# A change to a kernel

A Trainium2 kernel in raw Bass. Each change is traced through the code before it is run; then its result is given, and at the end why.

## The inputs

From the reference program:

~~~python
D_MODEL = 1024
BATCH = 1
SEQ = 256
DEPTH = 2
DEC_BATCH = 8
DEC_SEQ = 1
PAST_LEN = 2048
PAGE_SIZE = 128
N_EVEN = (DEPTH + 1) // 2
N_ODD = DEPTH // 2
MIX_WIDTH = D_MODEL
HG_HEADS = 4
HG_DK = 128
HG_DV = MIX_WIDTH // 2 // HG_HEADS
GLA_HEADS = 4
GLA_DV = MIX_WIDTH // 2 // GLA_HEADS
GLA_DK = GLA_DV // 2
GLA_RANK = 16
GLA_GATE_NORM = 16.0
ML_HEADS = 4
ML_DV = MIX_WIDTH // ML_HEADS
ML_DK = ML_DV // 2
CONV_W = 4
ML_QK = 2 * ML_HEADS * ML_DK
D_FF_DENSE = 2816
D_FF_EXPERT = 3584
N_EXPERTS = 8
TOP_K = 2
CHUNK = 64
EPS = 1e-5
ALPHA = (2.0 * DEPTH) ** 0.25
BETA = (8.0 * DEPTH) ** -0.25
EVEN_WIDTHS = (HG_HEADS * HG_DK, HG_HEADS * HG_DK, HG_HEADS * HG_DV, HG_HEADS * HG_DV,
               GLA_HEADS * GLA_DK, GLA_HEADS * GLA_DK, GLA_HEADS * GLA_DV, GLA_HEADS * GLA_DV,
               GLA_RANK)
EVEN_IN = (2 * HG_HEADS * HG_DK + 2 * HG_HEADS * HG_DV + 2 * GLA_HEADS * GLA_DK
           + 2 * GLA_HEADS * GLA_DV + GLA_RANK)
F32 = jnp.float32
~~~

The reference program's inputs, by name, type and shape:

~~~text
x_prompt: float32 [1, 256, 1024]
x_sample: float32 [8, 1, 1024]
state_hgrn: float32 [1, 8, 4, 128, 128]
state_gla: float32 [1, 8, 4, 64, 128]
state_mlstm_C: float32 [1, 8, 4, 128, 256]
state_mlstm_n: float32 [1, 8, 4, 128]
state_mlstm_m: float32 [1, 8, 4]
state_mlstm_conv: float32 [1, 8, 3, 1024]
w_in_even: float32 [1, 1024, 3600]
hg_lower_bounds: float32 [2, 512]
w_gk: float32 [1, 16, 256]
b_gk: float32 [1, 256]
gn_hg: float32 [1, 128]
gn_gla: float32 [1, 128]
w_out_even: float32 [1, 1024, 1024]
w1_dense: float32 [1, 1024, 2816]
w3_dense: float32 [1, 1024, 2816]
w2_dense: float32 [1, 2816, 1024]
w_in_odd: float32 [1, 1024, 3080]
b_gate_odd: float32 [1, 8]
conv_w: float32 [1, 4, 1024]
conv_b: float32 [1, 1024]
hn_w: float32 [1, 1024]
w_out_odd: float32 [1, 1024, 1024]
w_router: float32 [1, 1024, 8]
w1_moe: float32 [1, 8, 1024, 3584]
w3_moe: float32 [1, 8, 1024, 3584]
w2_moe: float32 [1, 8, 3584, 1024]
ln1_g: float32 [2, 1024]
ln1_b: float32 [2, 1024]
ln2_g: float32 [2, 1024]
ln2_b: float32 [2, 1024]
~~~

## The kernel

This version passes the check below. Parts that the changes do not touch are left out, as marked.

~~~python
import concourse.bass as bass
from concourse import mybir
from contextlib import ExitStack
import numpy as np
F32 = mybir.dt.float32
F32R = mybir.dt.float32r
I32 = mybir.dt.int32
U32 = mybir.dt.uint32
ALU = mybir.AluOpType
ACT = mybir.ActivationFunctionType
AX = mybir.AxisListType
P = 128
D = 1024
KD = D // P
NP_ = 256
NS = 8
N = NP_ + NS
# ... lines 18 to 35 left out
FE = 3584 // P
CAP = P
MAXPASS = -(-N // CAP)
TT = [(0, P), (P, P), (2 * P, NS)]
RING = 4
BLK = 512
NBLK = FE * P // BLK
GPJ = 3 * FE
NSPLIT = 4
W13_AT, W2_AT, ORDER = [], [], []
for _b in range(NBLK + 1):
    if _b < NBLK:
        W13_AT.append(len(ORDER))
        ORDER += [(_w, _b, _k) for _k in range(KD // 2) for _w in ("w1", "w3")]
    if _b > 0:
        W2_AT.append(len(ORDER))
        ORDER += [("w2", _b - 1, _f) for _f in range(BLK // P)]
assert len(ORDER) == GPJ
SILU_AT = {W13_AT[_b] + (11 if _b < NBLK - 1 else 10): _b for _b in range(NBLK)}
TURNED_AT = {(W13_AT[_b + 1] + 3 if _b < NBLK - 1 else W2_AT[_b - 1] + 1) + NSPLIT: _b for _b in range(NBLK)}
# ... lines 56 to 61 stand in the diff
STATE = 8256
SBUF_TOP, SBUF_LOW = 229344, 4224
ARENA_AT = SBUF_TOP - 4 * ARENA
SLOT = 3072
IN0 = [*range(0, 4), *range(20, 24), *range(4, 8), 16, 17, *range(24, 28), 18, 19, *range(12, 16), *range(8, 12)]
HF, GK, HI, GV, HQ, GQ, HGATE, GGATE = (0, 16, 20, 24, 4, 18, 8, 12)
# ... lines 68 to 80 left out
for _n, _w in [("lb0", HG), ("lb1", HG), ("bgk", GPAIR), ("gn_hg", 1), ("gn_gla", 1)] + [(v, KD) for v in LN_VECS] + [
        ("convb", KD), ("hn", KD)] + [(f"convw{j}", KD) for j in range(4)]:
    VEC[_n] = (_at, _at + _w)
# ... lines 84 to 86 left out
for _n, _w in [("ident", P), ("ones", P), ("causal64", CH), ("neg", P), ("before", P), ("iota", P), ("valid", 1),
               ("eps", 1), ("one", 1)]:
    CON[_n] = (_at, _at + _w)
    _at += _w
NCON = _at
def bc(ap, shape):
    return ap.to_broadcast(list(shape))
def decoder_step(nc, A):
    ctx = ExitStack()
    with ctx:
        filled = [SBUF_LOW]
        def sb(name, shape, dt=F32):
            filled[0] += -(-int(np.prod(shape[1:])) * 4 // 32) * 32
            assert filled[0] <= ARENA_AT, (name, filled[0], ARENA_AT)
            return ctx.enter_context(nc.sbuf_tensor(name, shape, dt))
        def in_arena(name, shape, dt, col):
            assert col + int(np.prod(shape[1:])) <= ARENA
            return nc.alloc_sbuf_tensor_at(name, shape, dt, offset=ARENA_AT + 4 * col)
        def sem(name):
            return ctx.enter_context(nc.semaphore(name))
        ring = sb("ring", [P, RING, SLOT])
        con = sb("con", [P, NCON])
        whi, wlo = sb("whi", [P, NSPLIT, D], F32R), sb("wlo", [P, NSPLIT, D], F32R)
        high, low = sb("high", [P, KD * N], F32R), sb("low", [P, KD * N], F32R)
        Xh, Xl = (t[:, :].rearrange("p (k n) -> p k n", k=KD) for t in (high, low))
        xgh, xgl = (t[:, 0:KD * CAP].rearrange("p (k n) -> p k n", k=KD) for t in (high, low))
        hTh, hTl = (t[:, KD * CAP:KD * CAP + 2 * BLK].rearrange("p (b f n) -> p b f n", b=2, f=4) for t in (high, low))
        vec = sb("vec", [P, NVEC])
        wgr = sb("wgr", [P, KD, RANK])
        wgate = sb("wgate", [P, KD, 2 * MH])
        wrout = sb("wrout", [P, KD, NE])
        wgk = sb("wgk", [RANK, GPAIR * P])
        bgate = sb("bgate", [MH, 2])
        m0 = sb("m0", [MH, NS])
        X = sb("X", [P, KD, N])
        R = sb("R", [P, KD, N])
        SQ = sb("SQ", [P, KD, N])
        state = in_arena("state", [P, STATE], F32, ARENA - STATE)
        arena = in_arena("arena", [P, ARENA], F32, 0)
        nm = sb("nm", [P, N])
        part = sb("part", [P, P])
        lbt = sb("lbt", [P, 3, HG])
        bank = [ctx.enter_context(nc.psum_tensor(f"bank{b}", [P, 512], F32))[:, :] for b in range(8)]
# ... lines 130 to 136 left out
        ident, ones = con_("ident"), con_("ones")
        eps, one = con_("eps"), con_("one")
        cur = [0]
# ... lines 140 to 176 left out
        yh0 = in_arena("yh0", [P, KD * N], F32R, YH_AT)
        yl0 = in_arena("yl0", [P, KD * N], F32R, ARENA - STATE + 6144)
# ... lines 179 to 185 left out
        cur[0] = 0
        hT = region(FD * N).rearrange("p (f n) -> p f n", f=FD)
        sil = region(2 * N).rearrange("p (a n) -> p a n", a=2)
        cur[0] = 0
# ... lines 190 to 194 left out
        vrow1 = ucsg[0:NS, 0:D]
# ... lines 196 to 199 left out
        vtokf = region(2 * D)
# ... lines 201 to 205 left out
        DK_AT = cur[0] - 2 * (384 + 384 + 256)
        vb1 = [qkf[:, 0:D], qkf[:, D:2 * D], vtokf[:, 0:D], vtokf[:, D:2 * D], arena[:, DK_AT:DK_AT + D],
               arena[:, DK_AT + D:DK_AT + 2 * D], ogf[:, 0:D], ogf[:, D:2 * D]]
# ... lines 209 to 226 left out
        assert cur[0] <= TOKENS_AT, cur[0]
# ... lines 228 to 230 left out
        h1 = R
        cur[0] = 0
        xtok = region(3 * D).rearrange("p (t n) -> p t n", t=3)
        sE = region(BLK)
        hb = region(BLK)
        xrow = region(D)
# ... lines 237 to 239 left out
        slot = region(2)
# ... lines 241 to 250 left out
        NJ = MAXPASS * NE
        jrank = region(3 * NJ).rearrange("p (t j) -> p t j", t=3)
        jgate = region(3 * NJ).rearrange("p (t j) -> p t j", t=3)
        crank = region(3)
# ... lines 255 to 264 stand in the diff
        slot_loaded = [sem(f"slot_loaded{i}") for i in range(RING)]
        high_ready, low_ready = sem("high_ready"), sem("low_ready")
        xh_ready, xl_ready = sem("xh_ready"), sem("xl_ready")
        x_loaded, small_loaded, scan_mask_loaded = [sem(f"x_loaded{i}") for i in range(2)], sem("small_loaded"), sem("scan_mask_loaded")
# ... lines 269 to 283 left out
        r_ready, centred, sq_ready, rstd_ready, scaled, x_ready = (sem("r_ready"), sem("centred"), sem("sq_ready"),
# ... lines 285 to 301 left out
        xtok_ready, route1, route2, sel_ready, more_ready = (sem("xtok_ready"), sem("route1"), sem("route2"),
                                                             sem("sel_ready"), sem("more_ready"))
        racc_ready = sem("racc_ready")
# ... lines 305 to 310 stand in the diff
        silE_ready, hb_ready, t_psum, hTh_ready, hT_ready = (sem("silE_ready"), sem("hb_ready"), sem("t_psum"),
                                                             sem("hTh_ready"), sem("hT_ready"))
        y_psum, yh_ready, yl_ready = sem("y_psum"), sem("yh_ready"), sem("yl_ready")
        lgT_ready, gt_ready, sc_psum, sc_added = sem("lgT_ready"), sem("gt_ready"), sem("sc_psum"), sem("sc_added")
# ... lines 315 to 330 left out
        LS = {(n, i): s for s, (n, i, _) in enumerate(loads)}
# ... lines 332 to 346 left out
        behind1 = {3: ["gg"], 5: [("vt1", 0)], 7: ["acol", "fw", ("bc", 0), ("bc", 1)], 8: [("kt1", 0), ("sc1", 0)],
                   9: [("kt1", 1), ("sc1", 1), ("ns", 0), ("vt1", 1)], 10: [("en", 0), ("num", 0), ("den", 0)], 11: [("C", 0), ("ns", 1)],
                   12: [("en", 1), ("num", 1), ("den", 1)], 13: [("hm", 0), ("bc", 2), ("tns", 0)],
                   14: [("kt1", 2), ("sc1", 2), ("C", 1)], 15: [("vt1", 2), ("ns", 2), ("hv", 0)],
                   16: [("en", 2), ("num", 2), ("den", 2)], 17: [("bc", 3), ("kt1", 3), ("sc1", 3), ("hm", 1)],
# ... lines 352 to 358 left out
        J = {n: i for i, n in enumerate(jobs)}
# ... lines 360 to 364 left out
        tiles += [(LS[("w13", f)], i, (n, f)) for f in range(FD) for i, n in enumerate(("h1", "h3"))]
# ... lines 366 to 368 left out
        tiles += [(LS[("w_in1", l[0])], m, ("y", i)) for l in IN1_LOADS for m, i in enumerate(l)]
# ... lines 370 to 372 left out
        last_tile = {load: n for n, (load, _, _) in enumerate(tiles)}
        SQ_ORDER = [[2, 3, 0, 1, 4, 5, 6, 7], [2, 3, 4, 0, 1, 5, 6, 7], [2, 3, 0, 1, 4, 5, 6, 7]]
        def squares_at(n, k):
            return KD * n + SQ_ORDER[n].index(k) + 1
        def shift_bank(n):
            return bank[J[("mix", n, 1)] % 8]
        SCALE_PARTS = [(0, 1), (1, 2), (2, 4), (4, 6), (6, 8)]
        def scaled_at(n, k):
            return len(SCALE_PARTS) * n + [i for i, (a, b) in enumerate(SCALE_PARTS) if a <= k < b][0] + 1
        def wait_slot_used(eng, load):
            eng.wait_ge(low_ready, last_tile[load] + 1)
        def wait_tile_used(eng, g):
# ... lines 385 to 387 left out
            elif name[1] < FD - 2:
# ... lines 389 to 414 left out
            def start(self, ins):
                ins.then_inc(self.s, 1)
                self.n += 1
# ... lines 418 to 421 left out
        def _(sp):
# ... lines 423 to 433 left out
            sp.dma_start(ring[:, 0, 0:D], A["w_in0"][IN0[0]]).then_inc(first_tile_loaded, 16)
            sp.dma_start(ring[:, 0, D:2 * D], A["w_in0"][IN0[1]]).then_inc(slot_loaded[0], 16)
# ... lines 436 to 446 left out
            def expert(job, row0, first=False):
                for f in range(FE):
                    if first and f < RING:
                        wait_slot_used(sp, NL + f - RING)
                    else:
                        sp.wait_ge(wlo_ready, job * GPJ + 3 * (f - RING + 1))
# ... lines 453 to 465 left out
        def _(pe):
# ... lines 467 to 502 left out
            def projection_by_inputs(first, last, stage):
                outs = [job(tiles[g][2])[:, 0:N] for g in range(first, last)]
                pe.wait_ge(low_ready, last)
# ... lines 506 to 524 left out
            spin_on_tile(bank[0][:, 0:N], 24, NSPLIT - 1).then_inc(spun, 1)
# ... lines 526 to 552 left out
            def turned_values(m):
                last = (HI if m < 2 else GV) + 2 * (m % 2) + 1
                wait_taken(pe, ("z", last))
# ... lines 556 to 566 left out
            def scores(part, pair):
                out = job((part, pair))
                j0, j1 = (0, HG) if part == "sch" else (HG, KT)
                first = heads_of(j0)[0]
# ... lines 571 to 594 left out
            def outputs(part, c):
                lo, a = CH * (c % 2), c // 2
                j0, j1 = (0, HG) if part == "oh" else (HG, KT)
                first = heads_of(j0)[0]
# ... lines 599 to 719 left out
            def shift_sum(n):
                pe.wait_ge(part_ready, 2)
                wait_taken(pe, ("mix", n, 1))
                for k in range(2):
                    pe.wait_ge(r_ready, KD * n + k + 1)
                    mm = pe.matmul(shift_bank(n)[:, 0:N], part[:], R[:, k, :], start=(k == 0), stop=(k == 1))
                mm.then_inc(shift_ready, 1)
            def centred_sum(n, k):
                pe.wait_ge(r_ready, KD * n + k + 1)
# ... lines 729 to 739 left out
            def out_projection(first, stage, n):
                if n == 2:
                    pe.wait_ge(low_ready, first + 1)
# ... lines 743 to 768 left out
            def layernorm():
                for k in range(KD):
                    pe.wait_ge(r_ready, KD * 3 + k + 1)
# ... lines 772 to 848 left out
            def key_scores(h):
                pe.wait_ge(qk_ready, max(QK1.index(h), QK1.index(MH + h)) + 1)
# ... lines 851 to 921 left out
            pe.wait_ge(qk_ready, max(QK1.index(h) for h in range(MH)) + 1)
# ... lines 923 to 986 left out
            def turned_tokens(t):
                t0, n = TT[t]
                for a in range(2):
                    out = job(("xt", t, a))
                    for i in range(4):
                        mm = pe.transpose(out[0:n, i * P:(i + 1) * P], X[:, 4 * a + i, t0:t0 + n], ident)
# ... lines 993 to 996 left out
            for t, (t0, n) in enumerate(TT):
                mm = pe.transpose(out[0:n, t * NE:(t + 1) * NE], logitsT[:, t0:t0 + n], ident[0:NE, 0:NE])
# ... lines 999 to 1013 left out
            def pick(j, b=SLOT_BANK):
                pe.wait_ge(g_ready, j + 1)
                for t, (_, n) in enumerate(TT):
                    mm = pe.matmul(bank[b][:, 0:2], G[0:n, t, :], picked[0:n, t, :], start=(t == 0), stop=(t == 2))
                mm.then_inc(slot_psum, 1)
            def gather_first():
                pe.wait_ge(g_ready, 1)
                pe.wait_ge(xtok_ready, 6)
                for k in range(KD):
                    for t, (_, n) in enumerate(TT):
                        mm = pe.matmul(bank[GATHER_BANK[k // 4]][:, (k % 4) * P:(k % 4 + 1) * P], xtok[0:n, t, k * P:(k + 1) * P],
# ... lines 1025 to 1027 left out
            def gather(j):
                pe.wait_ge(row_loaded, j * 16)
                for k in range(KD):
                    mm = pe.transpose(bank[GATHER_BANK[k // 4]][:, (k % 4) * P:(k % 4 + 1) * P], xrow[:, k * P:(k + 1) * P], ident)
                    if k % 4 == 3:
                        mm.then_inc(xg_psum, 1)
            def granule(j, g):
                pe.wait_ge(wlo_ready, j * GPJ + (g + 1))
# ... lines 1036 to 1043 stand in the diff
                        wh, wl = granule(j, g)
                        for kk in range(2):
                            k = 2 * kp + kk
                            c = slice(kk * BLK, (kk + 1) * BLK)
                            mm = split_product(bank[2 * (b % 2) + i], xgh[:, k, :], xgl[:, k, :], wh[:, c], wl[:, c],
# ... lines 1049 to 1052 left out
            def turn(j, b):
                pe.wait_ge(hb_ready, j * NBLK + (b + 1))
                for i in range(4):
                    mm = pe.transpose(bank[TURN_BANK][:, i * P:(i + 1) * P], hb[:, i * P:(i + 1) * P], ident)
                mm.then_inc(t_psum, 1)
# ... lines 1058 to 1065 stand in the diff
                    wh, wl = granule(j, W2_AT[b] + f)
                    c = slice(a * BLK, (a + 1) * BLK)
                    mm = split_product(bank[4 + a], hTh[:, b % 2, f, :], hTl[:, b % 2, f, :], wh[:, c], wl[:, c],
                                       b == 0 and f == 0, last and f == 3)
                    if a == 1:
# ... lines 1071 to 1090 stand in the diff
            def expert(j, last=False):
                hidden(j, 0, 1)
                for b in range(1, NBLK):
# ... lines 1094 to 1101 stand in the diff
                if not last:
                    gather(j + 1)
# ... lines 1104 to 1110 stand in the diff
            for b in range(8):
                wait_bank(b)
            spin(bank[spare_bank][:, 0:N], 6, Xh[:, 0, 0:P], Xh[:, 1, :])
            gather_first()
# ... lines 1115 to 1122 left out
            expert(more * NE + (NE - 1), last=True)
            layernorm()
        @block.scalar
        def _(act):
            own = Own(act, act_own)
            A_ = nc.scalar.activation
            def round_input(src, k, to=Xh):
                A_(to[:, k, :], src[:, k, :], ACT.Copy).then_inc(xh_ready, 1)
            def round_tile(g):
# ... lines 1132 to 1140 left out
                A_(whi[:, g % NSPLIT, :], ring[:, load % RING, part * D:(part + 1) * D], ACT.Copy).then_inc(high_ready, 1)
# ... lines 1142 to 1153 left out
            for h in range(HG):
# ... lines 1155 to 1157 left out
                if h == 0:
                    take("gr", gr_sb, ACT.Copy, rows=RANK).then_inc(freed("gr"), 1)
# ... lines 1160 to 1168 left out
            def take_values(s):
                i = IN0[s]
                take(("z", i), v0[:, i - HI, :], ACT.Copy).then_inc(freed(("z", i)), 1)
            def take_turned_values(m):
                take(("vt", m), vtok0[:, 2 * m:2 * m + 2].rearrange("p j a n -> p (j a n)"), ACT.Copy, n=512)\
# ... lines 1174 to 1177 left out
            def take_outputs(part, c):
                h0 = 0 if part == "oh" else HG
                A_(o0[:, h0:h0 + 4, c * CH:(c + 1) * CH], see(act, (part, c))[:, 0:4 * CH].rearrange("p (h t) -> p h t", h=4),
                   ACT.Copy).then_inc(freed((part, c)), 1)
            def take_query(j):
                z = see(act, ("z", GQ + j))
                for i in range(2):
                    r = slice(GLA_DK * i, GLA_DK * (i + 1))
                    own.start(A_(q0[r, HG + 2 * j + i, :], z[r, 0:N], ACT.Copy, scale=GLA_SCALE))
                own.wait()
                act.nop().then_inc(freed(("z", GQ + j)), 1)
            def take_sample_values(m):
                take(("vst", m), vrow[:, m * 512:(m + 1) * 512], ACT.Copy, n=512, rows=NS).then_inc(freed(("vst", m)), 1)
# ... lines 1191 to 1222 left out
            take(("z", GK), k0[:, HG, :], ACT.Copy).then_inc(freed(("z", GK)), 1)
            round_tile(13 + NSPLIT)
            take(("z", GK + 1), k0[:, HG + 1, :], ACT.Copy).then_inc(freed(("z", GK + 1)), 1)
            round_tile(14 + NSPLIT)
            take_values(14)
            take(("osh", 0), osh[:, 0:512], ACT.Copy, n=512).then_inc(freed(("osh", 0)), 1)
# ... lines 1229 to 1231 left out
            take(("osh", 1), osh[:, 512:1024], ACT.Copy, n=512).then_inc(freed(("osh", 1)), 1)
# ... lines 1233 to 1254 left out
            take("osg", osg, ACT.Copy, n=512).then_inc(freed("osg"), 1)
# ... lines 1256 to 1288 left out
            def square(n, k):
                if k < 2:
                    act.wait_ge(shifted, n + 1)
                else:
                    act.wait_ge(r_ready, KD * n + k + 1)
                A_(SQ[:, k, :], R[:, k, :], ACT.Square).then_inc(sq_ready, 1)
            def deviation(n):
                see(act, ("mean", n))
                act.wait_ge(sqsum_ready, n + 1)
                A_(SQ[:, 2, :], bank[J[("mean", n)] % 8][:, 0:N], ACT.Square, scale=1.0 / D).then_inc(meansq_ready, 1)
# ... lines 1299 to 1301 left out
            def gained(n, k):
                act.wait_ge(scaled, scaled_at(n, k))
                gain, shift = vec_(LN_OF[n][0], k), vec_(LN_OF[n][1], k)
                if n < 2:
                    A_(Xh[:, k, :], R[:, k, :], ACT.Identity, scale=gain, bias=shift).then_inc(xh_ready, 1)
                A_(X[:, k, :], R[:, k, :], ACT.Identity, scale=gain, bias=shift).then_inc(x_ready, 1)
# ... lines 1308 to 1325 left out
            def round_hidden(f):
# ... lines 1327 to 1331 left out
                A_(hidden_parts(f)[0], hT[:, f, :], ACT.Copy).then_inc(hh_ready, 1)
# ... lines 1333 to 1357 left out
            def tap(i):
# ... lines 1359 to 1363 left out
                A_(tail[:, i, :], z[:, NP_ - 3:NP_], ACT.Copy).then_inc(tap_ready, 1)
                A_(us[:, i, 3, :], z[:, NP_:N], ACT.Copy).then_inc(tap_ready, 1)
# ... lines 1366 to 1373 left out
            def take_values1(i):
                take(("y", V1 + i), v1[:, i, :], ACT.Copy).then_inc(freed(("y", V1 + i)), 1)
# ... lines 1376 to 1387 left out
            def decays1(h):
# ... lines 1389 to 1396 left out
                act.nop().then_inc(freed(("bc", h)), 1)
# ... lines 1398 to 1408 left out
            def take_state_products(p):
                if p >= 2:
                    act.wait_ge(psum_ready, J[("tns", p - 2)] + 1)
                take(("ns", p), nsb[:, p % 2, :], ACT.Copy, n=512).then_inc(freed(("ns", p)), 1)
# ... lines 1413 to 1549 left out
            def round_granule(j, g, first=False):
# ... lines 1551 to 1553 left out
                if not first:
                    act.wait_ge(granule_used, j * GPJ + (g + 1))
                A_(whi[:, g % NSPLIT, :], ring[:, s % RING, (g % 3) * D:(g % 3 + 1) * D], ACT.Copy).then_inc(whi_ready, 1)
            take("lgT", logitsT, ACT.Copy, rows=NE).then_inc(lgT_ready, 1)
# ... lines 1558 to 1561 left out
            for t, (t0, n) in enumerate(TT):
                for a in range(2):
                    take(("xt", t, a), xtok[0:n, t, a * 512:(a + 1) * 512], ACT.Copy, n=512, rows=n).then_inc(xtok_ready, 1)
# ... lines 1565 to 1567 left out
                act.dma_start(xrows[t0:t0 + n], xtok[0:n, t, :]).then_inc(rows_stored, 16)
# ... lines 1569 to 1572 left out
            for g in range(NSPLIT):
                round_granule(0, g, first=True)
            def take_gathered(j):
                for a in range(2):
                    act.wait_ge(xg_psum, j * 2 + (a + 1))
                    A_(xgh[:, 4 * a:4 * a + 4, :].rearrange("p k n -> p (k n)"), bank[GATHER_BANK[a]], ACT.Copy)\
                        .then_inc(xgh_ready, 1)
            def expert(j, last=False):
                nc.scalar.preload_act_table_set("silu_and_others")
                for g in range(AHEAD, GPJ):
                    round_granule(j, g)
                    if g in SILU_AT:
                        b = SILU_AT[g]
                        act.wait_ge(granule_used, j * GPJ + (W13_AT[b] + 8 + NSPLIT))
                        A_(sE, bank[2 * (b % 2)], ACT.Silu).then_inc(silE_ready, 1)
                    if g in TURNED_AT:
                        b = TURNED_AT[g]
                        act.wait_ge(t_psum, j * NBLK + (b + 1))
                        A_(hTh[:, b % 2].rearrange("p f n -> p (f n)"), bank[TURN_BANK], ACT.Copy).then_inc(hTh_ready, 1)
                if not last:
# ... lines 1593 to 1605 stand in the diff
            act.wait_ge(more_ready, 1)
            more = act.value_load(nmore[0:1, 0:1], min_val=0, max_val=MAXPASS - 1)
            with act.Fori(0, more * NE + (NE - 1)) as j:
                expert(j)
            expert(more * NE + (NE - 1), last=True)
            for k in range(KD):
                if k % 2 == 0:
                    act.wait_ge(centred, k // 2 + 1)
                A_(SQ[:, k, :], R[:, k, :], ACT.Square).then_inc(sq_ready, 1)
            nc.scalar.preload_act_table_set("natural_log_exp_and_others")
            act.wait_ge(psum_ready, NJOB + 2)
            own.settle(A_(nm[:], bank[1][:, 0:N], ACT.Ln, scale=1.0 / D, bias=eps))
            A_(nm[:], nm[:], ACT.Exp, scale=-0.5).then_inc(rstd_ready, 1)
            for k in range(KD):
                act.wait_ge(scaled, len(SCALE_PARTS) * 3 + k + 1)
                A_(X[:, k, :], R[:, k, :], ACT.Identity, bias=vec_(LN_OF[3][1], k)).then_inc(x_ready, 1)
        @block.vector
        def _(dve):
            own = Own(dve, dve_own)
            V = nc.vector
            def rest_of_input(src, k, stage):
                dve.wait_ge(xh_ready, KD * stage + (OUT0_ORDER.index(k) if stage == 1 else k) + 1)
                hi, lo = Xin[stage]
                V.tensor_tensor(lo[:, k, :], src[:, k, :], hi[:, k, :].bitcast(F32), ALU.subtract).then_inc(xl_ready, 1)
            def rest_of_tiles(first, last):
                for g in range(first, last):
                    load, part, _ = tiles[g]
                    dve.wait_ge(high_ready, g + 1)
                    V.tensor_tensor(wlo[:, g % NSPLIT, :], ring[:, load % RING, part * D:(part + 1) * D],
# ... lines 1635 to 1648 left out
            def distances(j0, j1):
# ... lines 1650 to 1653 left out
                V.tensor_tensor(chunks(g0)[:, j0:j1], bb, bc(bb[:, :, :, mid:mid + 1], [P, nj, NC, CH]), ALU.subtract)\
# ... lines 1655 to 1658 left out
            def scaled_keys_h():
# ... lines 1660 to 1662 left out
                V.tensor_tensor(ks[:, 0:HG, :], k0[:, 0:HG, NP_:N], bc(lbt[:, 2, :].unsqueeze(2), [P, HG, NS]), ALU.mult)\
# ... lines 1664 to 1675 left out
            def scaled_query(j):
# ... lines 1677 to 1680 left out
                own.settle(V.tensor_tensor(prod[:, h0:h0 + n, :], q0[:, h0:h0 + n, NP_:N], bc(ks[:, j:j + 1, :], [P, n, NS]),
                                           ALU.mult))
                V.tensor_tensor(q0[:, h0:h0 + n, :], q0[:, h0:h0 + n, :], bc(eq0[:, j:j + 1, :], [P, n, N]), ALU.mult)\
# ... lines 1684 to 1701 left out
            def probabilities(part, pair):
                h0 = 0 if part == "sch" else HG
                V.tensor_tensor(prob0[:, pair, h0:h0 + 4, :], see(dve, (part, pair))[:, 0:4 * CH].rearrange("p (h n) -> p h n", h=4),
                                bc(con_("causal64").unsqueeze(1), [P, 4, CH]), ALU.mult).then_inc(freed((part, pair)), 1)
# ... lines 1706 to 1818 left out
            def residual(n, k):
                V.scalar_tensor_tensor(out=R[:, k, :], in0=X[:, k, :], scalar=ALPHA, in1=see(dve, ("mix", n, k))[:, 0:N],
                                       op0=ALU.mult, op1=ALU.add).then_inc(r_ready, 1)
                dve.wait_ge(r_ready, KD * n + k + 1)
# ... lines 1823 to 1828 left out
            def centred_residual(n, k):
                dve.wait_ge(based, 3 * n + k // 2)
                V.tensor_tensor(R[:, k, :], R[:, k, :], see(dve, ("mix", n, k))[:, 0:N], ALU.add).then_inc(r_ready, 1)
                dve.wait_ge(r_ready, KD * n + k + 1)
# ... lines 1833 to 1847 left out
            def sum_to_fifth(n):
                dve.wait_ge(r_ready, KD * n + 6)
                own.settle(V.tensor_tensor(SQ[:, 6:8, :], R[:, 2:4, :], R[:, 4:6, :], ALU.add))
                own.settle(V.tensor_tensor(SQ[:, 7, :], SQ[:, 6, :], SQ[:, 7, :], ALU.add))
            def sum_to_sixth(n):
                dve.wait_ge(r_ready, KD * n + 7)
                V.tensor_tensor(SQ[:, 7, :], SQ[:, 7, :], R[:, 6, :], ALU.add).then_inc(dsum_ready, 1)
            def less_mean(n, k):
                return V.tensor_tensor(R[:, k:k + 2, :], R[:, k:k + 2, :], bc(SQ[:, 3, :].unsqueeze(1), [P, 2, N]), ALU.subtract)
            def scale(n, part):
                a, b = SCALE_PARTS[part]
                V.tensor_tensor(R[:, a:b, :], R[:, a:b, :], bc(nm[:].unsqueeze(1), [P, b - a, N]), ALU.mult).then_inc(scaled, 1)
# ... lines 1860 to 1941 left out
            for f in range(FD - 2):
                if f < 3:
                    sample_state(FD - 1 + f)
                if f == 3:
                    for t0, n in TT:
                        V.tensor_scalar(tokens[:, t0:t0 + n], con_("iota")[:, 0:n], float(t0 - N), None, ALU.add).then_inc(token_ready, 1)
# ... lines 1948 to 2212 left out
            def rest_of_granule(j, g):
                s = NL + g // 3
                dve.wait_ge(whi_ready, j * GPJ + (g + 1))
                V.tensor_tensor(wlo[:, g % NSPLIT, :], ring[:, s % RING, (g % 3) * D:(g % 3 + 1) * D],
                                whi[:, g % NSPLIT, :].bitcast(F32), ALU.subtract).then_inc(wlo_ready, 1)
# ... lines 2218 to 2220 left out
            for t, (t0, n) in enumerate(TT):
                own.start(V.tensor_scalar(picked[:, t, 0:1], token[:, 0:1], float(t0 - N), None, ALU.add))
# ... lines 2223 to 2236 left out
            io = bc(con_("iota")[:, 0:NE].unsqueeze(1), [P, 3, NE])
            own.start(V.tensor_tensor(oh, io, bc(ixf[:, :, 0:1], [P, 3, NE]), ALU.is_equal))
            own.start(V.tensor_tensor(oh2, io, bc(ixf[:, :, 1:2], [P, 3, NE]), ALU.is_equal))
# ... lines 2240 to 2246 left out
            own.start(V.tensor_tensor(gat, oh, bc(w12[:, 1, :].unsqueeze(2), [P, 3, NE]), ALU.mult))
            own.settle(V.tensor_tensor(w12[:, 2, :], w12[:, 0, :], w12[:, 1, :], ALU.mult))
            own.settle(V.tensor_tensor(oh2, oh2, bc(w12[:, 2, :].unsqueeze(2), [P, 3, NE]), ALU.mult))
# ... lines 2250 to 2259 left out
            for t in range(3):
                V.tensor_scalar(G[:, t, :], con_("iota"), crank[:, t:t + 1], None, ALU.is_equal).then_inc(gathered, 1)
# ... lines 2262 to 2268 left out
            def selection(j):
                V.tensor_copy(crank.unsqueeze(2), jrank[:, :, bass.ds(j, 1)]).then_inc(racc_ready, 1)
                V.tensor_copy(picked[:, :, 1:2], jgate[:, :, bass.ds(j, 1)]).then_inc(racc_ready, 1)
                dve.wait_ge(racc_ready, j * 2 + 2)
                for t in range(3):
                    V.tensor_scalar(G[:, t, :], con_("iota"), crank[:, t:t + 1], None, ALU.is_equal).then_inc(gathered, 1)
                dve.wait_ge(gathered, j * 3 + 3)
            def row_numbers(j, b=SLOT_BANK):
                dve.wait_ge(slot_psum, j + 1)
                V.tensor_copy(slotn, bank[b][:, 0:2]).then_inc(slot_ready, 1)
                V.tensor_scalar(row_at[:], bank[b][:, 0:1], float(N), None, ALU.add).then_inc(row_ready, 1)
            def slots(j):
# ... lines 2281 to 2287 stand in the diff
                    V.tensor_tensor(xgl[:, 4 * a:4 * a + 4, :].rearrange("p k n -> p (k n)"), bank[GATHER_BANK[a]],
# ... lines 2289 to 2296 stand in the diff
            V.tensor_copy(nmore[:], mcnt[0:1, 3:4]).then_inc(more_ready, 1)
            for g in range(NSPLIT):
                rest_of_granule(0, g)
            split_gathered(0)
            row_numbers(0, FIRST_SLOT_BANK)
            own.settle(V.tensor_scalar(R[:], X[:], ALPHA, None, ALU.mult))
            for g in range(NSPLIT, AHEAD):
                rest_of_granule(0, g)
# ... lines 2305 to 2315 stand in the diff
                        b = SILU_AT[g]
                        dve.wait_ge(silE_ready, j * NBLK + (b + 1))
                        V.scalar_tensor_tensor(out=hb, in0=sE, scalar=slot[:, 1:2], in1=bank[2 * (b % 2) + 1],
                                               op0=ALU.mult, op1=ALU.mult).then_inc(hb_ready, 1)
                    if g in TURNED_AT:
                        b = TURNED_AT[g]
                        dve.wait_ge(hTh_ready, j * NBLK + (b + 1))
# ... lines 2323 to 2329 stand in the diff
                        row_numbers(j + 1)
                if not last:
# ... lines 2332 to 2347 stand in the diff
            dve.wait_ge(r_ready, 4 * KD)
            dve.wait_ge(psum_ready, NJOB + 1)
            for i in range(KD // 2):
                pair = R[:, 2 * i:2 * i + 2, :]
                V.scalar_tensor_tensor(out=pair, in0=bc(bank[0][:, 0:N].unsqueeze(1), [P, 2, N]), scalar=-1.0 / D, in1=pair,
# ... lines 2353 to 2355 left out
            for k in range(KD):
                V.scalar_tensor_tensor(out=R[:, k, :], in0=R[:, k, :], scalar=vec_(LN_OF[3][0], k), in1=nm[:],
# ... lines 2358 to 2361 left out
        def _(pool):
# ... lines 2363 to 2371 left out
            Pv.iota(token[:, 0:1], [[0, 1]], base=0, channel_multiplier=1).then_inc(token_ready, 1)
            pool.wait_ge(small_loaded, 16 * 8)
            pool.dma_start(xrows[N:N + 1].rearrange("o (a n) -> o a n", a=KD), bc(con_("neg")[0:1].unsqueeze(1), [1, KD, P]))\
                .then_inc(zero_stored, 16)
# ... lines 2376 to 2382 left out
            wide = vrows[:, HG * P:D].rearrange("b (j i n) -> b j i n", j=GPAIR, i=2)
            pool.dma_start(vb[:, :, 0:HG, :].rearrange("p b j n -> p b (j n)"), bc(vrows[:, 0:HG * P].unsqueeze(0), [P, NS, HG * P]))\
                .then_inc(vb_loaded, 16)
            for i in range(2):
                r = slice(GLA_DK * i, GLA_DK * (i + 1))
                for j in range(GPAIR):
# ... lines 2389 to 2394 stand in the diff
                pool.dma_start(A["o_convs"], us[:, :, 1:4, :].rearrange("p j r b -> p j (r b)")).then_inc(stored1, 16)
                pool.wait_ge(rows_ready, 1)
                pool.dma_start(A["o_m"], rows[:, 4, NP_ - 1:N]).then_inc(stored1, 16)
# ... lines 2398 to 2405 left out
            for b in range(NS):
# ... lines 2407 to 2412 left out
                pool.dma_start(vb1[b], bc(vrows[b:b + 1], [P, D])).then_inc(vb1_loaded[b], 16)
            pool.wait_ge(cnew_ready, NS)
            pool.dma_start(A["o_Cs"], state[:, 0:8192]).then_inc(stored, 16)
            def fetch_rows():
                pool.indirect_dma_start(xrow, None, xrows, bass.IndirectOffsetOnAxis(ap=row_at[:, 0:1], axis=0))\
                    .then_inc(row_loaded, 16)
            pool.wait_ge(zero_stored, 16)
            pool.wait_ge(rows_stored, 16 * 3)
            pool.wait_ge(more_ready, 1)
            more = pool.value_load(nmore[0:1, 0:1], min_val=0, max_val=MAXPASS - 1)
            with pool.Fori(1, more * NE + NE) as j:
                pool.wait_ge(row_ready, j + 1)
# ... lines 2425 to 2430 stand in the diff
            wait_layer1_stored(pool)
            pool.wait_ge(stored, 16 * 2)
_OUT = {
# ... lines 2434 to 2442 left out
def _constants():
    p = np.arange(P)[:, None]
    f = np.arange(P)[None, :]
    parts = {
        "ident": (p == f), "ones": np.ones((P, P)), "causal64": (p % CH <= f[:, :CH]),
# ... lines 2448 to 2455 left out
def _layout(i):
# ... lines 2457 to 2468 left out
    a["w2"] = i["w2_dense"][0].reshape(FD, P, D)
    w = i["w_in_odd"][0]
    a["w_in1"] = _tiles(w[:, :3 * D])
    a["w_gate"] = w[:, 3 * D:].reshape(KD, P, 2 * MH).transpose(1, 0, 2)
    a["w_out1"] = _tiles(i["w_out_odd"][0])
    a["w_router"] = i["w_router"][0].reshape(KD, P, NE).transpose(1, 0, 2)
    def up(w):
        return w.reshape(NE, KD // 2, 2, P, NBLK, BLK).transpose(0, 4, 1, 3, 2, 5).reshape(NE, NBLK, KD // 2, P, D)
    parts = {"w1": up(i["w1_moe"][0]), "w3": up(i["w3_moe"][0]), "w2": i["w2_moe"][0].reshape(NE, NBLK, BLK // P, P, D)}
    moe = np.empty((NE, FE, P, 3, D), np.float32)
    for g, (name, b, c) in enumerate(ORDER):
        moe[:, g // 3, :, g % 3] = parts[name][:, b, c]
    a["w_moe"] = moe.reshape(NE * FE, P, 3 * D)
# ... lines 2482 to 2499 left out
def kernel(**inputs):
# ... lines 2501 to 2504 left out
    A = {n: nc.dram_tensor(f"in_{n}", t.shape, mybir.dt.from_np(t.dtype), kind="ExternalInput").ap()
# ... lines 2506 to 2528 left out
~~~

## The check

Each version is built for the chip and then run in the instruction-level simulator with its race detector on. The run must end, and the outputs must be finite and agree with the reference within bounds. A version can fail by a data race, a semaphore race, a deadlock, NaN or inf, wrong values, a read of memory that it has not written, or a refusal by the build. The simulator fills memory that was never written with NaN and refuses most reads of bytes that still belong to an earlier tile.

## Change 1, to the kernel above

~~~diff
--- before.py
+++ after.py
@@ -56,6 +56,8 @@
 TURN_BANK, SLOT_BANK, FIRST_SLOT_BANK = 6, 7, 5
 GATHER_BANK = [7, 2]
 SCATTER_BANK = [6, 7, 3, 2, 4, 5, 6, 7]
+SUM_BANK, SUM_AT = 7, [2, 3, 4, 5]
+SUM_ADDED_AT = {(W13_AT[_b + 1] if _i else W2_AT[_b - 1]) + NSPLIT - 1: 2 * _n + _i for _n, _b in enumerate(SUM_AT) for _i in range(2)}
 SELECT_AT, PICK_AT = 28, 56
 AHEAD = 8
 ARENA = 23376
@@ -255,10 +257,14 @@
         mcnt = region(4)
         yh = in_arena("yh", [P, D], F32R, -(-cur[0] // 8) * 8)
         yl = in_arena("yl", [P, D], F32R, -(-cur[0] // 8) * 8 + D)
+        yrow = in_arena("yrow", [P, D], F32, -(-cur[0] // 8) * 8 + 2 * D + N)
         GT = in_arena("GT", [P, N], F32R, -(-cur[0] // 8) * 8 + 2 * D)
         tokens = in_arena("tokens", [P, N], F32, TOKENS_AT)
         token = sb("token", [P, 1], I32)
         row_at = sb("row_at", [P, 1], I32)
+        sum_at = sb("sum_at", [P, 1], I32)
+        free_row = sb("free_row", [P, 2])
+        ysum = nc.dram_tensor("ysum", (N + P, D), F32).ap()
         xrows = nc.dram_tensor("xrows", (N + 1, D), F32).ap()
         idx = sb("idx", [P, 3, 8], U32)
         nmore = sb("nmore", [1, 1], I32)
@@ -305,6 +311,7 @@
         token_ready, slot_psum, slot_ready = sem("token_ready"), sem("slot_psum"), sem("slot_ready")
         row_ready, rows_stored, zero_stored, row_clear, row_loaded = (sem("row_ready"), sem("rows_stored"), sem("zero_stored"),
                                                                       sem("row_clear"), sem("row_loaded"))
+        sum_at_ready, y_added = sem("sum_at_ready"), sem("y_added")
         g_ready, xg_psum, gathered, xgh_ready, xgl_ready = (sem("g_ready"), sem("xg_psum"), sem("gathered"),
                                                             sem("xgh_ready"), sem("xgl_ready"))
         granule_used, whi_ready, wlo_ready = sem("granule_used"), sem("whi_ready"), sem("wlo_ready")
@@ -1036,8 +1043,6 @@
                 return whi[:, g % NSPLIT, :], wlo[:, g % NSPLIT, :]
             def hidden(j, b, first=0, last=KD // 2):
                 g0_ = W13_AT[b]
-                if b == 1:
-                    pe.wait_ge(sc_added, j * KD + 1)
                 for kp in range(first, last):
                     for i in range(2):
                         g = g0_ + 2 * kp + i
@@ -1058,8 +1063,8 @@
             def down(j, b, first=0, end=8):
                 if first == 0:
                     pe.wait_ge(hT_ready, j * NBLK + (b + 1))
-                if b == 0:
-                    pe.wait_ge(yl_ready, j * 2 + 1)
+                if b == 0 and first == 0:
+                    pe.wait_ge(yh_ready, j * 2 + 1)
                 last = b == NBLK - 1
                 for step in range(first, end):
                     f, a = step // 2, step % 2
@@ -1071,20 +1076,26 @@
                         mm.then_inc(granule_used, 1)
                     elif last and f == 3:
                         mm.then_inc(y_psum, 1)
-            def scatter(j, last):
+            def scatter(j):
                 for k in range(KD):
                     if k % 4 == 0:
-                        pe.wait_ge(yl_ready, j * 2 + (k // 4 + 2))
+                        pe.wait_ge(yl_ready, k // 4 + 1)
                     if k == 0:
-                        pe.wait_ge(gt_ready, j + 1)
-                    if k >= 6 and last:
+                        pe.wait_ge(gt_ready, 1)
+                    if k >= 6:
                         pe.wait_ge(r_ready, 3 * KD + (k - 5))
-                    elif k >= 6:
-                        pe.wait_ge(sc_added, j * KD + (k - 4))
                     out, y = bank[SCATTER_BANK[k]][:, 0:N], slice(k * P, (k + 1) * P)
                     pe.matmul(out, yh[:, y], GT[:], start=True, stop=False)
                     mm = pe.matmul(out, yl[:, y], GT[:], start=False, stop=True)
                     mm.then_inc(sc_psum, 1)
+            def turned_sum(j, k):
+                if k == 0:
+                    pe.wait_ge(y_added, j * 16 + 48)
+                else:
+                    pe.wait_ge(sc_added, k)
+                for t, (t0, n) in enumerate(TT):
+                    mm = pe.transpose(bank[SUM_BANK][:, t0:t0 + n], xtok[0:n, t, k * P:(k + 1) * P], ident[0:n, 0:n])
+                mm.then_inc(sc_psum, 1)
             def begin(j):
                 pe.wait_ge(xgl_ready, j * 2 + 3)
                 hidden(j, 0, 0, 1)
@@ -1094,8 +1105,12 @@
                     if W13_AT[b] > SELECT_AT + NSPLIT >= W13_AT[b - 1] and not last:
                         pick(j + 1)
                     hidden(j, b)
+                    if last and b in SUM_AT:
+                        turned_sum(j, 2 * SUM_AT.index(b))
                     if b < NBLK - 1:
                         down(j, b - 1)
+                    if last and b in SUM_AT:
+                        turned_sum(j, 2 * SUM_AT.index(b) + 1)
                 down(j, NBLK - 2, 0, 4)
                 turn(j, NBLK - 1)
                 down(j, NBLK - 2, 4, 8)
@@ -1104,7 +1119,8 @@
                 down(j, NBLK - 1)
                 if not last:
                     begin(j + 1)
-                scatter(j, last)
+                else:
+                    scatter(j)
             spare_bank = J[("xt", 0, 0)] % 8
             wait_bank(spare_bank)
             spin(bank[spare_bank][:, 0:N], 10, Xh[:, 0, 0:P], Xh[:, 1, :])
@@ -1593,13 +1609,17 @@
                     take_gathered(j + 1)
                     for g in range(GPJ, GPJ + NSPLIT - 1):
                         round_granule(j, g)
+                y = yh if last else yrow
                 act.wait_ge(y_psum, j + 1)
-                A_(yh[:, 0:BLK], bank[4], ACT.Copy).then_inc(yh_ready, 1)
+                if not last:
+                    act.wait_ge(y_added, j * 16 + 16)
+                A_(y[:, 0:BLK], bank[4], ACT.Copy).then_inc(yh_ready, 1)
                 act.wait_ge(granule_used, j * GPJ + (GPJ + NSPLIT))
-                A_(yh[:, BLK:D], bank[5], ACT.Copy).then_inc(yh_ready, 1)
+                A_(y[:, BLK:D], bank[5], ACT.Copy).then_inc(yh_ready, 1)
                 if not last:
                     for g in range(GPJ + NSPLIT - 1, GPJ + AHEAD):
                         round_granule(j, g)
+            act.nop().then_inc(yh_ready, 1)
             take_gathered(0)
             for g in range(NSPLIT, AHEAD):
                 round_granule(0, g)
@@ -2281,7 +2301,13 @@
                 dve.wait_ge(slot_ready, j * 2 + 1)
                 V.tensor_copy(slot, slotn).then_inc(slot_ready, 1)
                 dve.wait_ge(slot_ready, j * 2 + 2)
-                V.tensor_scalar(GT[:], tokens[:], slot[:, 0:1], None, ALU.is_equal).then_inc(gt_ready, 1)
+            def sum_rows(j):
+                V.scalar_tensor_tensor(out=free_row[:, 1:2], in0=slot[:, 0:1], scalar=0.0, in1=free_row[:, 0:1],
+                                       op0=ALU.is_equal, op1=ALU.mult).then_inc(sum_at_ready, 1)
+                dve.wait_ge(sum_at_ready, j * 2 + 1)
+                dve.wait_ge(y_added, j * 16 + 16)
+                V.scalar_tensor_tensor(out=sum_at[:], in0=free_row[:, 1:2], scalar=float(N), in1=slot[:, 0:1],
+                                       op0=ALU.add, op1=ALU.add).then_inc(sum_at_ready, 1)
             def split_gathered(j):
                 for a in range(2):
                     dve.wait_ge(xgh_ready, j * 2 + (a + 1))
@@ -2289,8 +2315,7 @@
                                     xgh[:, 4 * a:4 * a + 4, :].bitcast(F32).rearrange("p k n -> p (k n)"),
                                     ALU.subtract).then_inc(xgl_ready, 1)
             dve.nop().then_inc(xgl_ready, 1)
-            dve.nop().then_inc(sc_added, 1)
-            dve.nop().then_inc(yl_ready, 1)
+            own.start(V.tensor_scalar(free_row[:, 0:1], token[:, 0:1], 0.0, None, ALU.add))
             own.settle(V.tensor_scalar(mcnt[:, 1:2], mcnt[:, 0:1], float(CAP), None, ALU.is_gt))
             own.settle(V.tensor_scalar(mcnt[:, 2:3], mcnt[:, 0:1], float(2 * CAP), None, ALU.is_gt))
             own.settle(V.tensor_tensor(mcnt[:, 3:4], mcnt[:, 1:2], mcnt[:, 2:3], ALU.add))
@@ -2305,11 +2330,13 @@
             dve.wait_ge(more_ready, 1)
             more = dve.value_load(nmore[0:1, 0:1], min_val=0, max_val=MAXPASS - 1)
             def rest_of_y(j, a):
-                dve.wait_ge(yh_ready, j * 2 + (a + 1))
+                dve.wait_ge(yh_ready, j * 2 + (a + 2))
                 cols = slice(a * BLK, (a + 1) * BLK)
                 V.tensor_tensor(yl[:, cols], bank[4 + a], yh[:, cols].bitcast(F32), ALU.subtract).then_inc(yl_ready, 1)
             def expert(j, last=False):
                 slots(j)
+                if last:
+                    V.tensor_scalar(GT[:], tokens[:], slot[:, 0:1], None, ALU.is_equal).then_inc(gt_ready, 1)
                 for g in range(AHEAD, GPJ):
                     rest_of_granule(j, g)
                     if g in SILU_AT:
@@ -2323,7 +2350,12 @@
                         V.tensor_tensor(hTl[:, b % 2].rearrange("p f n -> p (f n)"), bank[TURN_BANK],
                                         hTh[:, b % 2].bitcast(F32).rearrange("p f n -> p (f n)"),
                                         ALU.subtract).then_inc(hT_ready, 1)
+                    if last and g in SUM_ADDED_AT:
+                        k = SUM_ADDED_AT[g]
+                        dve.wait_ge(sc_psum, k + 1)
+                        V.tensor_tensor(R[:, k, :], R[:, k, :], bank[SUM_BANK][:, 0:N], ALU.add).then_inc(sc_added, 1)
                     if g == SELECT_AT and not last:
+                        sum_rows(j)
                         selection(j + 1)
                         dve.nop().then_inc(g_ready, 1)
                     if g == PICK_AT and not last:
@@ -2332,16 +2364,16 @@
                     split_gathered(j + 1)
                     for g in range(GPJ, GPJ + NSPLIT - 1):
                         rest_of_granule(j, g)
+                if not last:
+                    for g in range(GPJ + NSPLIT - 1, GPJ + AHEAD):
+                        rest_of_granule(j, g)
+                    return
                 rest_of_y(j, 0)
                 rest_of_y(j, 1)
-                if not last:
-                    rest_of_granule(j, GPJ + NSPLIT - 1)
+                dve.wait_ge(sc_added, KD)
                 for k in range(KD):
-                    dve.wait_ge(sc_psum, j * KD + (k + 1))
-                    V.tensor_tensor(R[:, k, :], R[:, k, :], bank[SCATTER_BANK[k]][:, 0:N], ALU.add)\
-                     .then_inc(r_ready if last else sc_added, 1)
-                    if k % 2 == 1 and not last:
-                        rest_of_granule(j, GPJ + NSPLIT + k // 2)
+                    dve.wait_ge(sc_psum, KD + k + 1)
+                    V.tensor_tensor(R[:, k, :], R[:, k, :], bank[SCATTER_BANK[k]][:, 0:N], ALU.add).then_inc(r_ready, 1)
             with dve.Fori(0, more * NE + (NE - 1)) as j:
                 expert(j)
             expert(more * NE + (NE - 1), last=True)
@@ -2389,6 +2421,8 @@
                     pool.dma_start(vb[r, :, HG + j, :], bc(wide[:, j, i, :].unsqueeze(0), [GLA_DK, NS, P])).then_inc(vb_loaded, 16)
             pool.wait_ge(snew_ready, NS)
             pool.dma_start(A["o_state0s"], state[:, 0:6144]).then_inc(stored0, 16)
+            pool.wait_ge(zero_stored, 16)
+            pool.dma_start(ysum, bc(xrows[N:N + 1], [N + P, D])).then_inc(y_added, 16)
             pool.wait_ge(tap_ready, 3 * KD)
             with nc.allow_non_contiguous_dma(reason="three columns of each row"):
                 pool.dma_start(A["o_convp"], tail).then_inc(stored1, 16)
@@ -2425,6 +2459,14 @@
                 pool.wait_ge(xg_psum, j * 2)
                 pool.nop().then_inc(row_clear, 1)
                 fetch_rows()
+                pool.wait_ge(sum_at_ready, j * 2)
+                pool.wait_ge(yh_ready, j * 2 + 1)
+                pool.nop().then_inc(row_clear, 1)
+                pool.indirect_dma_start(ysum, bass.IndirectOffsetOnAxis(ap=sum_at[:, 0:1], axis=0), yrow[:], None,
+                                        compute_op=ALU.add).then_inc(y_added, 16)
+                pool.wait_ge(y_added, j * 16 + 16)
+            pool.dma_start(xtok[:, 0:2, :], ysum[0:2 * P].rearrange("(t p) n -> p t n", t=2)).then_inc(y_added, 16)
+            pool.dma_start(xtok[0:NS, 2, :], ysum[2 * P:N]).then_inc(y_added, 16)
             pool.wait_ge(out_ready, 1)
             pool.dma_start(A["o_y"], X[:]).then_inc(stored, 16)
             pool.wait_ge(stored0, 32)
~~~

### Trace

1. Hunks in order.
- Constants: `SUM_BANK` 7, `SUM_AT`, `SUM_ADDED_AT`.
- Memory: `yrow` in the arena behind GT; `sum_at`, `free_row` in SBUF; DRAM `ysum` (N + P rows). New semaphores `sum_at_ready`, `y_added`.
- PE: `hidden` loses its `sc_added` wait, and `down` waits on `yh_ready`. `scatter` is for the last expert only, and `turned_sum` transposes `xtok` into bank 7.
- ACT: y goes to `yrow`, or to `yh` in the last expert, with a seeding nop on `yh_ready`.
- DVE: `sum_rows`, GT only in the last expert, the eight adds from bank 7, and a shortened tail.
- Pool: fills `ysum`, scatter-adds each trip, then loads `xtok`.

2. Row numbers. Live slots hold token − N, from −264 to −1; empty slots hold 0, since `row_at` adds N to reach row N. `free_row[:, 1]` is p for an empty slot and 0 for a live one. `sum_at` is therefore the token (0..263), or 264 + p (264..391). `ysum` has 392 rows, so every index is in bounds. Are they unique in one DMA? Tokens differ within an expert and the spare rows differ by p. That meets the rule in the Trainium skill's DMA page that scatter indices be unique.

3. `ysum` contents. The fill copies `xrows[N:N+1]` after `zero_stored` reaches 16. That row comes from `con_("neg")[0:1]`; the lines defining `neg` are left out, while the semaphore's name says zero. The old code already gathers this row for empty slots. Does the fill precede the first add? ACT waits `y_added` 0*16+16 before writing `yrow`, and Pool waits `yh_ready` 3 behind it. Ordered.

4. `y_added` arithmetic, with J = more*8+7. The fill gives 16 and trip j brings it to 16+16j, matching Pool's wait. Trip 1: 32; trip 4: 80; trip J: 16+16J. The two loads then bring it to 48+16J, exactly `turned_sum`'s `j * 16 + 48` at j=J. Both loads share the semaphore. Could one partial count satisfy an earlier threshold? ACT and DVE wait at most for 16(J−1)+16 = 16J, already reached, and PE needs the full sum. No mixed count matters.

5. `yh_ready`. The nop gives 1 and expert j brings it to 2j+3. PE's `down(j, 0)` waits 2j+1, so both copies of expert j−1 are out of banks 4 and 5. Pool trip j waits 2j+1, hence y of expert j−1. `rest_of_y(J, a)` waits 2J+a+2, exactly copy a. These agree.

6. Reuse of `yrow` and `sum_at`. ACT in expert j waits 16j+16, when the adds for experts 0..j−1 have landed. DVE waits for the same value before its second instruction in `sum_rows(j)`. Pool trip j waits `sum_at_ready` 2j, both increments of expert j−1. The intermediate `free_row[:, 1:2]` is guarded by the wait for 2j+1. `slot` still belongs to expert j, because `row_numbers(j+1)` writes only `slotn`.

7. Pool deadlock? Trip j takes `row_ready` j+1 and `xg_psum` 2j, issues the row fetch, and only then waits for y of expert j−1. PE's `gather(j)` needs only the fetch. Expert j's DVE at g=28 waits for the add of y(j−1), which needs only finished work. No cycle.

8. Last expert positions. `W13_AT` is 0,8,20,32,44,56,68 and `W2_AT` is 16,28,40,52,64,76,80. Keys are 31,35,43,47,55,59,67,71 for k=0..7. At g=31, DVE has needed granule 27 used, and PE runs `turned_sum(0)` right after 20..27. PE then consumes 28..31, already made, and waits `sc_added` 1. At g=35 granule 31 must be used, which `down(1)` does before `turned_sum(1)`. Middle: 55 follows granule 51, the end of block 4. Last: 71 needs 67, the end of `down(4)`. The turned-hidden work for b=1 is at g=27, ahead of `down(1)`. No cycle.

9. Bank 7. In the last expert there is no pick or gather. Its earlier gather use was read before `xgl_ready`, which `begin` awaits. Transposes of widths 128, 128 and 8 fill columns 0:264, within 512 fp32; none accumulates. Each next one waits `sc_added` k. Scatter k=1 reuses bank 7 without a wait for `sc_added` 8. Can it overtake the add at g=71? PE waits `yl_ready` 1, incremented by a later DVE instruction. The PSUM page calls VectorE's queue strict FIFO, and the vector page says an unheld next instruction may start earlier. Here `hb` at g=78 and `hT` follow with PE waits, far behind the add, and DVE sits through `yh_ready` too. There is no plausible overlap.

10. Removed waits. The old `sc_added` wait in `hidden` and the `yl_ready` wait in `down` guarded scatter's banks; between experts no scatter exists now. Banks 2 and 3 are released through `hb_ready`; gather's bank 2 through `xgl_ready`. Scatter k=4,5 waits `yl_ready` 2, after both bank reads; k=6,7 waits `r_ready` 25 and 26, the adds of k=0 and 1. `sc_psum` counts 1..8, then 9..16, match DVE.

11. `xtok` overwrite. Its readers are `gather_first` (Pool waited `xg_psum` 2) and the row stores (`rows_stored` 48). Both loads keep partitions in dim 0 and fill every row the transposes read.

12. Space. `yrow` starts 2D+N behind the aligned cursor. `xtok`, `sE`, `hb` and `xrow` take 5120 columns, the router tables add roughly 750, so it ends near 9200, below `state` at 15120. `TOKENS_AT` is not printed, but layer 1's cursor must fit under it. Could layer 1 stores still read those columns when ACT writes `yrow`? The sources' places and earlier waits are left out. SBUF outside the arena: visible tensors sum to about 135680 with `vec` estimated; 64 more gives 135744 against `ARENA_AT` 135840. It fits as far as printed.

13. Operands. `sum_at` is I32 written from fp32 as `row_at` is. The accumulating indirect DMA is issued from Pool, the required engine, fp32 to fp32. `own.start` on `free_row` is followed by settles. R's second adds wait `sc_added` 8.

14. Nothing printed fails. The riskiest new access is the scatter-add into `ysum`, closed by unique `sum_at` and Pool's `y_added` wait each trip. Remaining doubts are the unseen layer 1 stores under `yrow` and the 96 bytes of slack. The forecast is a pass.

Verdict before the run: it passes the check (chance of passing: 77 in 100).

### Result

The version passed the check. It also gave the right result on a Trainium2 chip.

## Why change 1 passed

A near version deadlocked:

~~~text
DeadlockException: Deadlock detected!
simulate(): machine quiescent with 14 timeline(s) still parked — deadlock:
  Core 0: PE waits for DVE, DVE waits for ACT, ACT waits for PE.
  The program has branches, so an instruction said to be still to come may never run.
  Core 0: PE is stuck at I-6748 (Matmult, kernel.py:1097): sc_added (Sem246) is 0 and must be >= 1. DVE I-11864 (TensorTensor, kernel.py:2355) would add 1, but comes 1 instruction after I-11862, where DVE is stuck; 7 more instructions would add to it.
[cut]
~~~

From that version to this one:

~~~diff
--- before.py
+++ after.py
@@ -58,5 +58,5 @@
 SCATTER_BANK = [6, 7, 3, 2, 4, 5, 6, 7]
 SUM_BANK, SUM_AT = 7, [2, 3, 4, 5]
-SUM_ADDED_AT = {W2_AT[_b - 1] + NSPLIT + _i: [2 * _n + _i] for _n, _b in enumerate(SUM_AT) for _i in range(2)}
+SUM_ADDED_AT = {(W13_AT[_b + 1] if _i else W2_AT[_b - 1]) + NSPLIT - 1: 2 * _n + _i for _n, _b in enumerate(SUM_AT) for _i in range(2)}
 SELECT_AT, PICK_AT = 28, 56
 AHEAD = 8
@@ -1108,7 +1108,8 @@
                     if last and b in SUM_AT:
                         turned_sum(j, 2 * SUM_AT.index(b))
-                        turned_sum(j, 2 * SUM_AT.index(b) + 1)
                     if b < NBLK - 1:
                         down(j, b - 1)
+                    if last and b in SUM_AT:
+                        turned_sum(j, 2 * SUM_AT.index(b) + 1)
                 down(j, NBLK - 2, 0, 4)
                 turn(j, NBLK - 1)
@@ -2351,7 +2352,7 @@
                                         ALU.subtract).then_inc(hT_ready, 1)
                     if last and g in SUM_ADDED_AT:
-                        for k in SUM_ADDED_AT[g]:
-                            dve.wait_ge(sc_psum, k + 1)
-                            V.tensor_tensor(R[:, k, :], R[:, k, :], bank[SUM_BANK][:, 0:N], ALU.add).then_inc(sc_added, 1)
+                        k = SUM_ADDED_AT[g]
+                        dve.wait_ge(sc_psum, k + 1)
+                        V.tensor_tensor(R[:, k, :], R[:, k, :], bank[SUM_BANK][:, 0:N], ALU.add).then_inc(sc_added, 1)
                     if g == SELECT_AT and not last:
                         sum_rows(j)
~~~

Most fragile is the last expert's handshake on bank 7. `turned_sum` for k ≥ 1 waits `sc_added` k, while DVE reaches the matching add only after `rest_of_granule(j, g)`. Granule g needs ACT's `whi`, and ACT's wait on `granule_used` (g + 1, with a head start of NSPLIT) needs PE to have used granule g − 4. This code rule decides the case: an add that PE awaits must not sit behind a granule that needs later PE work.

The key 31 for k=0 needs granule 27, the last of `hidden(j, 2)`. PE then passes `down(j, b - 1)`, granules 28..31, before `turned_sum` 1. The key 35 needs granule 31, already used. The other pairs, 43/47, 55/59 and 67/71, repeat this.

The near version put k=0 at `W2_AT[_b - 1] + NSPLIT + _i`, which is 32, needing granule 28. It also issued both `turned_sum` calls before `down`. PE therefore stood at `sc_added` 0, needing 1, in front of granule 28. DVE stood at I-11862, just before the add I-11864. That stop is likely granule 32's subtract waiting on `whi_ready`, with ACT on `granule_used`. This matches PE→DVE→ACT→PE.

The trace in hindsight. The forecast was right. Step 8 decided it: keys 31,35,43,47,55,59,67,71 and the granules 27, 31, 51 and 67 recount correctly, and it checks both the DVE position and PE's place around `down`. The counts for `y_added` (16+16j, then 48+16J) and `yh_ready` (2j+1, 2j+3), and the space sum of 135744 against 135840, also recount. Two reasons are false, though the conclusions drawn from them hold. Step 6 says that `row_numbers(j+1)` writes only `slotn`; it also writes `row_at`, but it leaves `slot` alone, as the step needs. Step 10 says that the old `yl_ready` wait in `down` guarded scatter's banks. The `sc_added` wait did that. The `yl_ready` wait, for 2j+1, guarded DVE's `rest_of_y` reads of y in banks 4 and 5. Between experts only ACT's copies now read y there, so the `yh_ready` wait of step 5 takes its place.

Step 12 rested on left-out lines and an estimated `vec`. The build accepting the kernel settles the fit, and the clean race detector run settles the layer 1 stores under `yrow` for the simulator. Step 9's reuse of bank 7 is likewise clean there. The correct chip result supports both but excludes no rare timing. Step 3 left the contents of `neg` unseen; the correct values support a zero row.

To carry over. When a PE step that waits for a DVE reply is inserted into a pipeline with a fixed number of buffered granules, compute which granule must already be used before DVE can reach that reply, and check that PE uses it before the waiting step.
